# A change to a kernel

A Trainium2 kernel in Tile. Each change is traced through the code before it is run; then its result is given, and at the end why.

## The inputs

From the reference program:

~~~python
D_MODEL = 1024
BATCH = 1
SEQ = 512
DEPTH = 1
GLA_HEADS = 4
GLA_DK = 64
GLA_DV = 128
GLA_LOWRANK = 16
GLA_TAU = 16.0
GLA_CHUNK = 64
MOBA_HEADS = 8
MOBA_DH = 64
MOBA_BLOCK = 256
MOBA_TOPK = 3
MOBA_QCHUNK = 128
REL_BUCKETS = 32
REL_MAX_DIST = 128
MEM_LEN = 256
MEM_HEADS = 4
MEM_DH = 128
N_GROUPS = 4
EXPERTS_PER_GROUP = 8
N_EXPERTS = N_GROUPS * EXPERTS_PER_GROUP
TOPK_IN_GROUP = 2
D_EXPERT = 512
MOE_BLOCK = 128
EPS = 1e-6
GLA_QK = GLA_HEADS * GLA_DK
GLA_V = GLA_HEADS * GLA_DV
MOBA_W = MOBA_HEADS * MOBA_DH
MEM_W = MEM_HEADS * MEM_DH
IN_SPLITS = (GLA_QK, GLA_QK, GLA_V, GLA_V, GLA_LOWRANK, MOBA_W, MOBA_W, MOBA_W, D_MODEL, D_MODEL)
D_IN = sum(IN_SPLITS)
SPLIT_POINTS = tuple(sum(IN_SPLITS[:i + 1]) for i in range(len(IN_SPLITS) - 1))
kernel_name = 'hybrid_gla_moba_hmoe_block'
_drawn_inputs = setup_inputs
def setup_inputs(seed: int = 0) -> dict:
    key = jax.random.key(seed)
    ks = jax.random.split(key, 26)
    f32 = jnp.float32
    L = DEPTH
    def nrm(k, shape, scale):
        return jax.random.normal(k, shape, f32) * scale
    def gain(k, shape):
        return 1.0 + 0.02 * jax.random.normal(k, shape, f32)
    return {
        'x': nrm(ks[0], (BATCH, SEQ, D_MODEL), 1.0),
        'mem': nrm(ks[1], (BATCH, MEM_LEN, D_MODEL), 1.0),
        'g_mem': gain(ks[2], (D_MODEL,)),
        'rel_bias': nrm(ks[3], (REL_BUCKETS, MOBA_HEADS), 0.5),
        'g_mix': gain(ks[4], (L, D_MODEL)),
        'w_in': nrm(ks[5], (L, D_MODEL, D_IN), D_MODEL ** -0.5),
        'w_alpha_up': nrm(ks[6], (L, GLA_LOWRANK, GLA_QK), GLA_LOWRANK ** -0.5),
        'b_alpha': nrm(ks[7], (L, GLA_QK), 0.1),
        'g_gla_head': gain(ks[8], (L, GLA_HEADS, GLA_DV)),
        'w_proj_gla': nrm(ks[9], (L, GLA_V, D_MODEL), GLA_V ** -0.5),
        'w_proj_moba': nrm(ks[10], (L, MOBA_W, D_MODEL), MOBA_W ** -0.5),
        'w_out': nrm(ks[11], (L, D_MODEL, D_MODEL), D_MODEL ** -0.5),
        'g_cross': gain(ks[12], (L, D_MODEL)),
        'w_cq': nrm(ks[13], (L, D_MODEL, MEM_W), D_MODEL ** -0.5),
        'w_ckv': nrm(ks[14], (L, D_MODEL, 2 * MEM_W), D_MODEL ** -0.5),
        'w_co': nrm(ks[15], (L, MEM_W, D_MODEL), MEM_W ** -0.5),
        'g_moe': gain(ks[16], (L, D_MODEL)),
        'w_router_group': nrm(ks[17], (L, D_MODEL, N_GROUPS), D_MODEL ** -0.5),
        'b_router_group': nrm(ks[18], (L, N_GROUPS), 0.01),
        'w_router_expert': nrm(ks[19], (L, D_MODEL, N_EXPERTS), D_MODEL ** -0.5),
        'b_router_expert': nrm(ks[20], (L, N_EXPERTS), 0.01),
        'w_exp_gate': nrm(ks[21], (L, N_EXPERTS, D_MODEL, D_EXPERT), D_MODEL ** -0.5),
        'w_exp_up': nrm(ks[22], (L, N_EXPERTS, D_MODEL, D_EXPERT), D_MODEL ** -0.5),
        'w_exp_down': nrm(ks[23], (L, N_EXPERTS, D_EXPERT, D_MODEL), D_EXPERT ** -0.5),
        'g_final': gain(ks[24], (D_MODEL,)),
    }
def setup_inputs(seed=0):
    import zlib
    import numpy as np
    out = dict(_drawn_inputs(seed))
    spreads = {}
    factors = {'g_mem': 6.391,
     'g_gla_head': 3.826,
     'g_cross': 8.0,
     'b_router_group': 22.688,
     'b_router_expert': 26.8,
     'g_final': 8.145,
     'g_moe': 8.0}
    for name, (base, spread) in spreads.items():
        noise = np.random.default_rng([zlib.crc32(name.encode()), seed]).standard_normal(out[name].shape)
        drawn = base * np.exp(spread * noise) if base else spread * noise
        out[name] = __import__('jax').numpy.asarray(drawn.astype(out[name].dtype))
    for name, factor in factors.items():
        out[name] = (out[name] * factor).astype(out[name].dtype)
    return out
~~~

## The kernel

This version passes the check below. Parts that the changes do not touch are left out, as marked.

~~~python
import math
from contextlib import ExitStack
from itertools import islice
import numpy as np
import concourse.bass as bass
import concourse.tile as tile
from concourse import mybir
from concourse._compat import with_exitstack
F32 = mybir.dt.float32
F32R = mybir.dt.float32r
BF16 = mybir.dt.bfloat16
I16 = mybir.dt.int16
I32 = mybir.dt.int32
U8 = mybir.dt.uint8
U32 = mybir.dt.uint32
AF = mybir.ActivationFunctionType
ALU = mybir.AluOpType
AX = mybir.AxisListType
P = 128
T = 512
NT = T // P
D = 1024
KD = D // P
NE = 32
CAP = 64
ESTR = 512
NX = (2 * T) // CAP
MASKED = -1.0e30
LOWEST = -3.0e38
EPS = 1e-6
def _t5_buckets():
    n = np.arange(256)
    nf = np.maximum(n, 1).astype(np.float32)
    large = 16 + (np.log(nf / np.float32(16)) / np.float32(math.log(8.0)) * np.float32(16)).astype(np.int32)
    large = np.minimum(large, 31)
    return np.where(n < 16, n, large)
def _shape_constants():
    p = np.arange(P)
    tri = ((p[:, None] <= p[None, :]) & (p[:, None] // 64 == p[None, :] // 64)).astype(np.float32)
    upper = (p[:, None] < p[None, :]).astype(np.float32)
    jcode = np.array([ESTR * e + s for e in range(4) for s in range(CAP)], np.int16).view(np.float32)
    e512 = np.arange(NE, dtype=np.float32) * ESTR
    row = np.concatenate([jcode, e512, np.arange(NE, dtype=np.float32), np.arange(NX, dtype=np.float32)])
    keep = np.concatenate(
        [np.eye(P, dtype=np.float32), np.tile(row, (P, 1)), (p % CAP).astype(np.float32)[:, None]], axis=1
    )
    onehot = np.zeros((P, 256), np.float32)
    bucket = _t5_buckets()
    for u in range(256):
        onehot[bucket[255 - u], u] += 1.0
        onehot[31, u] -= 1.0
    early = np.concatenate([tri, upper, onehot], axis=1)
    return np.ascontiguousarray(keep), np.ascontiguousarray(early)
C_KEEP, C_EARLY = _shape_constants()
def bcast_rows(ap, n):
    return bass.AP(tensor=ap.tensor, offset=ap.offset, ap=[[0, P], [1, n]])
@with_exitstack
def block_kernel(ctx, tc, x, mem, g_mem, rel_bias, g_mix, w_in, w_alpha_up, b_alpha, g_gla_head, w_proj_gla,
                 w_proj_moba, w_out, g_cross, w_cq, w_ckv, w_co, g_moe, w_router_group, b_router_group,
                 w_router_expert, b_router_expert, w_exp_gate, w_exp_up, w_exp_down, g_final, c_keep, c_early,
                 out):
    nc = tc.nc
    V, S, G, PE, SY = nc.vector, nc.scalar, nc.gpsimd, nc.tensor, nc.sync
# ... lines 64 to 67 left out
    cp = ctx.enter_context(tc.tile_pool(name="cp", bufs=1))
    bp = ctx.enter_context(tc.tile_pool(name="bp", bufs=NB))
    mp = ctx.enter_context(tc.tile_pool(name="mp", bufs=MB))
    sp = ctx.enter_context(tc.tile_pool(name="sp", bufs=4))
    pp = ctx.enter_context(tc.tile_pool(name="pp", bufs=8, space=bass.MemoryType.PSUM))
    dp = ctx.enter_context(tc.tile_pool(name="dp", bufs=1, space=bass.MemoryType.DRAM))
    ctx.enter_context(tc.manual_schedule(engines=MANUAL))
    def blk(name, shape, dt=F32):
        return bp.tile([P] + list(shape), dt, tag="b", name=name)
    packed = []
    def med(name, shape, dt=F32, parts=P):
        if packed and name in ("oha", "hid"):
            return packed[0](shape)
        return mp.tile([parts] + list(shape), dt, tag="m", name=name)
    def small(name, shape, dt=F32):
        few = math.prod(shape) <= 8
        return sp.tile([P] + list(shape), dt, tag="few" if few else f"s_{name}", name=name, bufs=NS if few else 1)
    def ps(name, shape, parts=P):
        return pp.tile([parts] + list(shape), F32, tag="p", name=name)
    def cut(b):
        at = [0]
        def take(shape, dt=F32):
            size = math.prod(shape) * mybir.dt.size(dt) // 4
            o, at[0] = at[0], at[0] + size
            ap = b[:, o:at[0]]
            if dt != F32:
                ap = ap.bitcast(dt)
            return ap.rearrange("p (a b) -> p a b", b=shape[-1]) if len(shape) > 1 else ap
        return take
    def rows2(name, n, w=T, dt=F32):
        per = 1024 // w
        b = [blk(f"{name}{i}", [per, w], dt) for i in range(-(-n // per))]
        return [b[k // per][:, k % per, :] for k in range(n)]
    def hilo(name, n=KD, w=T):
        return rows2(name + "h", n, w, F32R), rows2(name + "l", n, w, F32R)
    def f(ap):
        return ap.bitcast(F32)
    def mm3(o, lh, ll, rh, rl, first, last):
        PE.matmul(o, lh, rh, start=first, stop=False)
        PE.matmul(o, lh, rl, start=False, stop=False)
        PE.matmul(o, ll, rh, start=False, stop=last)
    def mm(o, l, r, first=True, last=True, **kw):
        PE.matmul(o, l, r, start=first, stop=last, **kw)
    def tcol(t):
        return slice(t * P, (t + 1) * P)
    marks = set()
    def weave(main, fill):
        for req in main:
            if isinstance(req, str):
                while req not in marks:
                    next(fill)
            else:
                while req > 0:
                    step = next(fill, None)
                    if step is None:
                        break
                    req -= step
    def drain(*gens):
        for g in gens:
            for _ in g:
                pass
    def steps(g, n):
        for _ in range(n):
            next(g, None)
    def chain(*gens):
        for g in gens:
            yield from g
    plan, loaded, ready, used = [], [], [], [0]
    def wview(w):
        return w.rearrange("(k p) n -> p k n", p=P)
    def add_feat(w, c0, nt):
        for i in range(nt):
            plan.append((wview(w)[:, :, c0 + i * P:c0 + (i + 1) * P], KD, P))
    def add_rows(w, c0, n, kparts=(4, 4)):
        kk = 0
        for kn in kparts:
            plan.append((wview(w)[:, kk:kk + kn, c0:c0 + n], kn, n))
            kk += kn
# ... lines 146 to 166 left out
    for c in range(2):
        for q in range(2):
            plan.append((wview(w_co)[:, 2 * q:2 * q + 2, 512 * c:512 * c + 512], 2, 512))
    def split(hi, lo, src, eng=V):
        S.activation(hi, src, AF.Copy)
        eng.tensor_tensor(lo, src, f(hi), op=ALU.subtract)
    def wload(n):
        while len(loaded) < min(n, len(plan)):
            src, k, w = plan[len(loaded)]
            raw = blk("wraw", [k, w])
            SY.dma_start(raw, src)
            loaded.append(raw)
    def wsplit(n, eng=V):
        wload(n)
        while len(ready) < min(n, len(plan)):
            _, k, w = plan[len(ready)]
            hi, lo = blk("whi", [k, w], F32R), blk("wlo", [k, w], F32R)
            split(hi, lo, loaded[len(ready)], eng)
            ready.append((hi, lo))
    def wnext(k, n):
        i = used[0]
        assert plan[i][1:] == (k, n), (i, plan[i][1:], k, n)
        used[0] += 1
        wload(i + 1 + AHEAD)
        wsplit(i + 1 + SAHEAD)
        return ready[i]
    keep = cp.tile([P, C_KEEP.shape[1]], F32, name="keep")
    x_in = [blk(f"xi{t}", [D]) for t in range(NT)]
    g_row = bp.tile([1, D], F32, tag="b", name="g_row")
# ... lines 196 to 205 left out
    ident = keep[:, 0:128]
# ... lines 207 to 211 left out
    first, route = cut(blk("first", [D])), cut(blk("route", [D]))
# ... lines 213 to 220 left out
    neghalf = cp.tile([P, 4], F32, name="neghalf")
    ones_c = cp.tile([P, 1], BF16, name="ones_c")
# ... lines 223 to 230 left out
    def keep_warm(n):
        o = ps("warm", [P])
        for _ in range(n):
            mm(o, ones_b, ones_b)
# ... lines 235 to 238 left out
        g_ps = ps("gb_ps", [512])
# ... lines 240 to 255 left out
    def norm_rows(rows, gain):
        return scaled_rows(rows, rms_scale(rows), gain)
    def scaled_rows(rows, r, gain):
        xr = blk("xr", [D])
        V.scalar_tensor_tensor(xr, rows, r, gain, op0=ALU.mult, op1=ALU.mult)
        return xr
    class Feat:
        def __init__(self, name, n=KD, w=T):
            self.per = 1024 // w
            self.hb = [blk(f"{name}h{i}", [self.per, w], F32R) for i in range(n // self.per)]
            self.lb = [blk(f"{name}l{i}", [self.per, w], F32R) for i in range(n // self.per)]
            self.hi = [self.hb[k // self.per][:, k % self.per, :] for k in range(n)]
            self.lo = [self.lb[k // self.per][:, k % self.per, :] for k in range(n)]
        def put(self, k0, cols, src):
            parts = [((k0 + j) // self.per, src[:, j:j + self.per, :]) for j in range(0, src.shape[1], self.per)]
            for b, part in parts:
                S.activation(self.hb[b][:, :, cols], part, AF.Copy)
            for b, part in parts:
                V.tensor_tensor(self.lb[b][:, :, cols], part, f(self.hb[b][:, :, cols]), op=ALU.subtract)
    def to_feat(xr, dst, t, between=lambda: None):
        for h in range(2):
            if h:
                between()
            t_ps = ps("tps", [4, P])
            for j in range(4):
                PE.transpose(t_ps[:, j, :], xr[:, (4 * h + j) * P:(4 * h + j + 1) * P], ident)
            dst.put(4 * h, tcol(t), t_ps)
    def feat(o, wh, wl, xh, xl, us=0.65):
        nk = len(xh)
        for k in range(nk):
            mm3(o, wh[:, k, :], wl[:, k, :], xh[k], xl[k], k == 0, k == nk - 1)
            yield us
    def in_feat(n, evac, src, mark=None, w=T):
        for i in range(n):
            wh, wl = wnext(KD, P)
            o = ps("fo", [w])
            yield from feat(o, wh, wl, src.hi, src.lo, 0.65 * w / T)
            evac(i, o)
        marks.add(mark)
    def in_rows(n, evac, src, nt=NT, mark=None):
        acc = [ps(f"ro{t}", [n]) for t in range(nt)]
# ... lines 297 to 313 left out
    V.tensor_tensor_reduce(out=junk[:, 1], in0=x_in[0][:, 512:], in1=x_in[0][:, 512:], scale=1.0 / D, scalar=EPS,
                           op0=ALU.mult, op1=ALU.add, accum_out=ssq[:, 1:2])
# ... lines 316 to 332 left out
    used[0] = 5
# ... lines 334 to 365 left out
    tbd = dp.tile([8, P, 384], F32, name="tbd")
    tbias = []
    def load_bias():
        SY.dma_start(tbd, tb.rearrange("h (a u) -> h a u", a=1).to_broadcast([8, P, 384]))
        tbias.extend(rows2("tbias", 8, 256))
        tap = tbd[:, :, :]
        for h in range(8):
            SY.dma_start(tbias[h], bass.AP(tensor=tap.tensor, offset=tap.offset + 127 + P * 384 * h,
                                           ap=[[383, P], [1, 256]]))
    kmT, qmT, vm = [], [], []
    halves = slice(0, 64), slice(64, 128)
    def keys(i, o):
        hl = rows2(f"km{i}", 4, dt=F32R)
        for a, own in enumerate(halves):
# ... lines 380 to 383 left out
        for a, own in enumerate(halves):
# ... lines 385 to 388 left out
        for a, own in enumerate(halves):
# ... lines 390 to 393 left out
    def queries(i, o):
        rows = rows2(f"qm{i}", 2, dt=F32R)
        for a, own in enumerate(halves):
            S.activation(rows[a][own], o[own], AF.Copy, scale=0.125)
        for a, own in enumerate(halves):
            V.scalar_tensor_tensor(rows[a][halves[1 - a]], o[own], 0.125, f(rows[a][own]), op0=ALU.mult,
                                   op1=ALU.subtract)
            qmT.append(rows[a])
    def project():
        yield from in_feat(2, lambda i, o: S.activation(qk[2 + i], o, AF.Copy), hT)
        yield from in_feat(2, lambda i, o: S.activation(qk[i], o, AF.Copy, scale=0.125), hT, mark="qk")
        for j in range(2):
            yield from in_rows(256, lambda t, o: S.activation(vg[t][:, 256 * j:256 * j + 256], o, AF.Copy), hT)
        marks.add("v")
        yield from in_feat(4, keys, hT)
        yield from in_feat(4, queries, hT)
        vm.extend(rows2("vm", NT))
        for j in range(2):
            yield from in_rows(256, lambda t, o: S.activation(vm[t][:, 256 * j:256 * j + 256], o, AF.Copy), hT)
    gla_out = []
    def gla():
# ... lines 415 to 443 left out
        def c3(ap):
            return ap.rearrange("p (c t) -> p c t", t=64)
# ... lines 446 to 497 left out
        for t in range(NT):
            G.tensor_tensor(rg[t], rg[t], ghb, op=ALU.mult)
        def finish(t, ot):
            t_ps = ps("ogt", [4, P])
            for h in range(4):
                PE.transpose(t_ps[:, h, :], ot[:, h, :], ident)
            og.put(0, tcol(t), t_ps)
# ... lines 505 to 544 left out
    def gates():
        for z in (zg, zm):
            z.extend(rows2("z", 8))
            yield from in_feat(8, lambda i, o: S.activation(z[i], o, AF.Copy), hT)
    def moba():
        def scores(hp, i):
            L = (i + 1) * P
# ... lines 552 to 575 left out
        def normalise(i, res):
            for pr, sm in res:
                if i > 1:
                    V.tensor_tensor(sm[:, 0:1], sm[:, 0:1], sm[:, 1:2], op=ALU.add)
                ri = small("ri", [1])
                V.reciprocal(ri, sm[:, 0:1])
                V.tensor_scalar(pr[:, 0:(i + 1) * P], pr[:, 0:(i + 1) * P], ri, None, op0=ALU.mult)
        def transposed(i, res):
            pts = []
            for pr, _ in res:
                t_ps = ps("ptp", [i + 1, P])
                for j in range(i + 1):
                    PE.transpose(t_ps[:, j, :], pr[:, tcol(j)], ident)
                pt = med("pt", [i + 1, P])
                S.activation(pt, t_ps, AF.Copy)
                pts.append(pt)
            return pts
        def values(hp, i, pts, o_ps):
            for j in range(i + 1):
                for half in range(2):
                    h = 2 * hp + half
                    sl = slice(64 * half, 64 * half + 64)
                    mm(o_ps[sl, tcol(i)], vm[j][:, h * 64:(h + 1) * 64], pts[half][:, j, :], j == 0, j == i,
                       skip_group_check=True)
        items = [(hp, i) for hp in range(4) for i in range(NT)]
        prev, o_ps = None, {}
        def finish(hp, i, pts):
            if i == 0:
                o_ps[hp] = ps("mo_ps", [T])
            values(hp, i, pts, o_ps[hp])
            if i == NT - 1:
                split(om.hi[hp], om.lo[hp], o_ps[hp])
# ... lines 608 to 654 left out
    def out_half(c):
        wos = [wnext(2, 512) for q in range(4)]
        def part(o, t, ks):
            for k in ks:
                mm3(o, mT.hi[k][:, tcol(t)], mT.lo[k][:, tcol(t)], wos[k // 2][0][:, k % 2, :],
                    wos[k // 2][1][:, k % 2, :], k == 0, k == KD - 1)
# ... lines 661 to 689 left out
    def queries(h, o):
        split(qc[0][h], qc[1][h], o)
        if h == 1:
            S.activation(small("warm", [1]), neghalf[:, 0:1], AF.Exp)
        wsplit(used[0] + QW[h])
# ... lines 695 to 707 left out
    gcol = cp.tile([P, KD], F32, name="gcol")
# ... lines 709 to 714 left out
    gfeat = cp.tile([P, KD], F32, name="gfeat")
    V.tensor_copy(gfeat.rearrange("p (q j) -> p j q", j=2), gps2)
    V.tensor_tensor(wr, wr, gcol.rearrange("p (k a) -> p k a", a=1).to_broadcast([P, KD, 40]), op=ALU.mult)
    SC = 1.0 / math.sqrt(128.0)
# ... lines 719 to 723 left out
    def c_scores(t):
        sc_c[t] = [ps("cs_ps", [2, 256]) for hh in range(2)]
        for h in range(4):
            mm3(sc_c[t][h // 2][:, h % 2, :], qc[0][h][:, tcol(t)], qc[1][h][:, tcol(t)], kc[0][:, h, :], kc[1][:, h, :],
                True, True)
# ... lines 729 to 740 left out
    def c_normalise(t):
        for pr, sm in pr_c[t]:
            ri = small("ri2", [2])
            V.reciprocal(ri, sm)
            for a in range(2):
                V.tensor_scalar(pr[:, a, :], pr[:, a, :], ri[:, a:a + 1], None, op0=ALU.mult)
    def c_transpose(t):
        pt_c[t] = ptc = blk("ptc", [4, 2, P])
        for hh, (pr, _) in enumerate(pr_c.pop(t)):
            t_ps = ps("ptc_ps", [4, P])
            for a in range(2):
                for j in range(2):
                    PE.transpose(t_ps[:, 2 * a + j, :], pr[:, a, tcol(j)], ident)
            S.activation(ptc[:, 2 * hh:2 * hh + 2].rearrange("p a j q -> p (a j) q"), t_ps, AF.Copy)
    def c_values(t):
        ptc = pt_c.pop(t)
        o_ps = ps("co_ps", [4, P])
        for h in range(4):
            for j in range(2):
                mm(o_ps[:, h, :], vc[:, j, tcol(h)], ptc[:, h, j, :], j == 0, j == 1)
        oc[t] = med("och", [4, P], F32R), med("ocl", [4, P], F32R)
        split(*oc[t], o_ps)
# ... lines 763 to 775 left out
    def c_residual(t, c):
        xs = x_sb[t][:, 512 * c:512 * c + 512]
        V.tensor_tensor(xs, x2o.pop((t, c)), xs, op=ALU.add)
        junk = med("sqj", [512])
        S.activation(junk, xs, AF.Square, scale=1.0 / math.sqrt(D), accum_out=ssq[t][:, c:c + 1])
    def c_feat(t, h):
        t_ps = ps("hx_ps", [4, P])
        for j in range(4):
            PE.transpose(t_ps[:, j, :], x_sb[t][:, (4 * h + j) * P:(4 * h + j + 1) * P], ident)
        S.activation(hx[t][:, 4 * h:4 * h + 4, :], t_ps, AF.Copy)
    def c_logits(t):
        l_ps = ps("l_ps", [40])
        for k in range(KD):
            mm(l_ps, hx[t][:, k, :], wr[:, k, :], k == 0, k == KD - 1)
        V.scalar_tensor_tensor(lg[:, t, :], l_ps, r2[t], rbias, op0=ALU.mult, op1=ALU.add)
    def c_scale(t):
        ms = small("ms", [1])
        V.scalar_tensor_tensor(ms, ssq[t][:, 0:1], EPS, ssq[t][:, 1:2], op0=ALU.add, op1=ALU.add)
        r2[t] = small("rr", [1])
        G.tensor_tensor(r2[t], ms, neghalf[:, 0:1], op=ALU.pow)
    def paired(x):
        return x.rearrange("a (q p j) -> a q j p", p=P, j=2)
    def c_high(t):
        S.activation(xrh[t].rearrange("a (q j p) -> a q j p", p=P, j=2), paired(x_sb[t]), AF.Copy, scale=r2[t])
    def c_low(t):
        for q in range(KD // 2):
            h = slice(2 * q * P, 2 * (q + 1) * P)
            lo, hi = (x[t][:, h].rearrange("a (j p) -> a j p", j=2) for x in (xrl, xrh))
            V.scalar_tensor_tensor(lo, x_sb[t][:, h].rearrange("a (p j) -> a j p", j=2), r2[t], f(hi), op0=ALU.mult,
                                   op1=ALU.subtract)
    def load_gate_up(e):
        for q in range(4):
            for w in (w_exp_gate, w_exp_up):
                b = blk("we", [2, 512])
                SY.dma_start(b, wexp(w, e, 2 * q, 2 * q + 2))
                yield b
    def load_down(e):
        for q in range(4):
            b = blk("we", [D])
            SY.dma_start(b.rearrange("p (k n) -> p k n", k=1), wexp(w_exp_down, e, q, q + 1))
            yield b
    experts = [chain(load_gate_up(e), load_down(e)) for e in range(NE)]
    blocks = [[] for _ in range(NE)]
    eloads = [0]
    def eload(n):
        while eloads[0] < min(n, 12 * NE):
            e = eloads[0] // 12
            blocks[e].append(next(experts[e]))
            eloads[0] += 1
    def wexp(w, e, k0, k1):
        rows = w[0][e] if isinstance(e, int) else w[0][e].rearrange("a k n -> (a k) n")
        return rows[k0 * P:k1 * P, :].rearrange("(p k) n -> p k n", p=P)
    def rt(name, shape, dt=F32):
        return cp.tile([P] + list(shape), dt, name="rt_" + name)
    def bc(ap, shape):
        return ap.to_broadcast([P] + shape)
    gl = lg[:, :, 0:4]
    top = [route([NT, 8]) for i in range(3)]
    gm, m1, m2 = (m[:, :, 0:1] for m in top)
    OH = [route([NT, NE]) for i in range(2)]
    OHb = rt("OHb", [NT, NE], BF16)
    code = rt("code", [NT, 2])
    def first_max(i, vals, t):
        V.max(top[i][:, t, :], vals)
        at = small("at", [8], U32)
        V.max_index(at, top[i][:, t, :], vals)
        pos = small("pos", [1])
        V.tensor_copy(pos, at[:, 0:1])
        return pos
# ... lines 845 to 856 left out
    def c_code(t):
        rk_ps = ps("rk_ps", [NE])
        mm(rk_ps, ones_b, e4, True, False)
        for s in range(t):
            mm(rk_ps, ones_b, OHb[:, s, :], False, False)
        mm(rk_ps, upper, OHb[:, t, :], False, True)
        for i in range(2):
            junk = small("rkj", [NE])
            V.tensor_tensor_reduce(out=junk, in0=rk_ps, in1=OH[i][:, t, :], scale=1.0, scalar=0.0, op0=ALU.mult,
                                   op1=ALU.add, accum_out=code[:, t, i:i + 1])
    def tile_hots(oh, rel, t, ns, a=None):
        a = med("oha", [ns]) if a is None else a
        V.tensor_scalar(a, jc[:, 0:ns], rel[:, t, 0:1], None, op0=ALU.is_equal)
        V.scalar_tensor_tensor(oh[:, t, :], jc[:, 0:ns], rel[:, t, 1:2], a, op0=ALU.is_equal, op1=ALU.add)
    def c_gather_part(t, kk, q):
        for a in range(2):
            mm(g0[kk][:, a, :], (xrh, xrl)[q][t][:, tcol(2 * kk + a)], oh[:, t, :], t == 0 and a == 0 and q == 0,
               t == NT - 1 and q == 1, skip_group_check=True)
    def c_gather(t, kks=range(KD // 2)):
        for kk in kks:
            if t == 0:
                g0[kk] = ps("g_ps", [2, 4 * CAP])
            for q in range(2):
                if not (t == NT - 1 and q == 0):
                    c_gather_part(t, kk, q)
            if t == NT - 1:
                k = 2 * kk
                S.activation(xT[k], g0[kk][:, 0, :], AF.Copy, scale=gfeat[:, k:k + 1])
                V.tensor_scalar(xT[k + 1], g0[kk][:, 1, :], gfeat[:, k + 1:k + 2], None, op0=ALU.mult)
    ge, gs, ex, den = (route([NT, n]) for n in (4, 1, 1, 1))
    wts = rt("wts", [NT, 2])
    sid = rt("sid", [NE])
    cw = []
    def c_weights():
        V.tensor_tensor(ge, gl, bc(gm, [NT, 4]), op=ALU.subtract)
        V.tensor_tensor(ex, m2, m1, op=ALU.subtract)
        S.activation(ge, ge, AF.Exp)
        S.activation(ex, ex, AF.Exp)
        V.tensor_reduce(gs, ge, axis=AX.X, op=ALU.add)
        V.scalar_tensor_tensor(den, ex, 1.0, gs, op0=ALU.add, op1=ALU.mult)
        V.reciprocal(wts[:, :, 0:1], den)
        V.tensor_tensor(wts[:, :, 1:2], wts[:, :, 0:1], ex, op=ALU.mult)
        V.tensor_scalar(sid, e512, pslot, None, op0=ALU.add)
    def c_bcast():
        cw.extend((med("codes", [2, T], I16), blk("wts", [2, T])))
        for q, src in enumerate((code, wts)):
            for i in range(2):
                b_ps = ps("cb_ps", [T])
                for t in range(NT):
                    PE.transpose(b_ps[:, tcol(t)], bc(src[:, t, i:i + 1], [P]), ident)
                S.activation(cw[q][:, i, :], b_ps, AF.Copy)
                yield
    g0, oh = {}, blk("oh", [NT, 4 * CAP], F32R)
    xT = rows2("xT", KD, 4 * CAP)
# ... lines 911 to 920 left out
    wco.extend(wnext(2, 512) for _ in range(2))
# ... lines 922 to 926 left out
    wco.extend(wnext(2, 512) for _ in range(2))
# ... lines 928 to 978 left out
    def spill_list():
        ct_ps = ps("ct_ps", [NE])
        for t in range(NT):
            mm(ct_ps, ones_b, OHb[:, t, :], t == 0, t == NT - 1)
        extra = rt("extra", [NE])
        V.tensor_scalar(extra, ct_ps, float(CAP), None, op0=ALU.is_gt)
        for j in range(2, T // CAP):
            V.scalar_tensor_tensor(extra, ct_ps, float(CAP * j), extra, op0=ALU.is_gt, op1=ALU.add)
        yield
        cum = [rt(f"cum{i}", [NE]) for i in range(2)]
        V.tensor_copy(cum[0], extra)
        for j in range(5):
            src, dst, w = cum[j % 2], cum[(j + 1) % 2], 1 << j
            V.tensor_copy(dst[:, 0:w], src[:, 0:w])
            V.tensor_tensor(dst[:, w:NE], src[:, w:NE], src[:, 0:NE - w], op=ALU.add)
        cum = cum[1]
        yield
        le = med("le", [NX, NE])
        cum_b = bc(cum.rearrange("p (a n) -> p a n", a=1), [NX, NE])
        V.tensor_tensor(le, cum_b, bc(ix.rearrange("p (x a) -> p x a", a=1), [NX, NE]), op=ALU.is_le)
        xe = rt("xe", [NX])
        V.tensor_reduce(xe, le, axis=AX.X, op=ALU.add)
        yield
        V.tensor_tensor(le, cum_b, le, op=ALU.mult)
        xb = rt("xb", [NX])
        V.tensor_reduce(xb, le, axis=AX.X, op=ALU.max)
        yield
        V.tensor_tensor(xb, ix, xb, op=ALU.subtract)
        V.tensor_scalar(xb, xb, 1.0, float(CAP), op0=ALU.add, op1=ALU.mult)
        V.scalar_tensor_tensor(xb, xe, float(ESTR), xb, op0=ALU.mult, op1=ALU.add)
        xi = rt("xi", [1 + NX], I32)
        V.tensor_copy(xi[:, 0:1], cum[:, NE - 1:NE])
        V.tensor_scalar(xi[:, 1:1 + NX], xe, float(NE - 1), None, op0=ALU.min)
        spilled.extend((xi, xb))
    def group_hots(g):
        rel = small("rel", [NT, 2])
        V.tensor_scalar(rel, code, -float(4 * ESTR * g), None, op0=ALU.add)
        oh = blk("oh", [NT, 4 * CAP], F32R)
        for t in range(NT):
            tile_hots(oh, rel, t, 4 * CAP)
        return oh
    def gather(oh, xT, ns):
        for k in range(KD):
            o = ps("g_ps", [ns])
            for t in range(NT):
                for q, src in enumerate((xrh, xrl)):
                    mm(o, src[t][:, tcol(k)], oh[:, t, :], t == 0 and q == 0, t == NT - 1 and q == 1)
            S.activation(xT[k], o, AF.Copy, scale=gfeat[:, k:k + 1])
            yield
    def slot_rows(codes):
        ot = med("ot", [T], F32R)
        oa = ps("oa", [T])
        V.tensor_scalar(oa, cw[0][:, 0, :], codes, None, op0=ALU.is_equal)
        V.scalar_tensor_tensor(ot, cw[0][:, 1, :], codes, oa, op0=ALU.is_equal, op1=ALU.add)
        ws = small("ws", [2])
        for i in range(2):
            V.scalar_tensor_tensor(oa, cw[0][:, i, :], codes, cw[1][:, i, :], op0=ALU.is_equal, op1=ALU.mult,
                                   accum_out=ws[:, i:i + 1])
        V.tensor_tensor(ws[:, 0:1], ws[:, 0:1], ws[:, 1:2], op=ALU.add)
        return ot, ws
    def gate_up(g_ps, k, xk, w):
        for c in range(2):
            for q in range(2):
                mm(g_ps[64 * c:64 * c + 64, q, :], xk, w[2 * (k // 2) + q][:, k % 2, 256 * c:256 * c + 256],
                   k == 0 and q == 0, k == KD - 1, skip_group_check=True)
    def hidden(g_ps, ws):
        hid = med("hid", [4, P])
        row = hid[:, 0:2, :].rearrange("p a b -> p (a b)")
        S.activation(row, g_ps[:, 0, :], AF.Silu)
        V.scalar_tensor_tensor(row, row, ws[:, 0:1], g_ps[:, 1, :], op0=ALU.mult, op1=ALU.mult)
        return hid
    def hidden_t(hid):
        t_ps = ps("ht_ps", [2, P])
        for a in range(2):
            PE.transpose(t_ps[:, a, :], hid[:, a, :], ident)
        S.activation(hid[:, 2:4, :], t_ps, AF.Copy)
        return hid[:, 2:4, :]
    def down(hid_t, w):
        y_ps = [ps("y_ps", [512]) for c in range(2)]
        for ft in range(4):
            for c in range(2):
                mm(y_ps[c][64 * c:64 * c + 64], hid_t[:, ft % 2, 64 * (ft // 2):64 * (ft // 2) + 64],
                   w[8 + ft][:, 512 * c:512 * c + 512], ft == 0, ft == 3, skip_group_check=True)
        ys = [med("ys", [512], F32R) for c in range(2)]
        for c in range(2):
            ho, lo = slice(64 * c, 64 * c + 64), slice(64 - 64 * c, 128 - 64 * c)
            S.activation(ys[c][ho], y_ps[c][ho], AF.Copy)
            V.tensor_tensor(ys[c][lo], y_ps[c][ho], f(ys[c][ho]), op=ALU.subtract)
        return ys
    def combine(ot, ys):
        for t in range(NT):
            for c in range(2):
                o = ps("c_ps", [512])
                mm(o, ot[:, tcol(t)], ys[c])
                xs = x_sb[t][:, 512 * c:512 * c + 512]
                V.tensor_tensor(xs, o, xs, op=ALU.add)
                yield t, c
    def overflow(xi, xb):
        n_extra = nc.values_load(xi[0:1, 0:1], min_val=0, max_val=NX - 1,
                                 skip_runtime_bounds_check_because="2 T assignments fill fewer than NX whole blocks")
        with tc.For_i(0, n_extra, 1, iteration_sync='staggered') as i:
            e = nc.sync.value_load(xi[0:1, bass.ds(i + 1, 1)], min_val=0, max_val=NE - 1)
            packed.append(cut(blk("loop", [D])))
            w = list(load_gate_up(bass.ds(e, 1)))
            base = small("base", [1])
            V.tensor_copy(base, xb[:, bass.ds(i, 1)])
            rel = small("relx", [NT, 2])
            V.tensor_scalar(rel, code, base, None, op0=ALU.subtract)
            codes = small("codes", [1])
            V.tensor_tensor(codes, pslot, base, op=ALU.add)
            oh, part, xT = blk("oh", [NT, CAP], F32R), med("oha", [CAP]), rows2("xT", KD, CAP)
            for t in range(NT):
                tile_hots(oh, rel, t, CAP, part)
            drain(gather(oh, xT, CAP))
            ot, ws = slot_rows(codes)
            g_ps = ps("gu_ps", [2, 256])
            for k in range(KD):
                gate_up(g_ps, k, xT[k], w)
            w += load_down(bass.ds(e, 1))
            drain(combine(ot, down(hidden_t(hidden(g_ps, ws)), w)))
            packed.clear()
    acc = {}
    def x_half(t, c):
        return x_sb[t][:, 512 * c:512 * c + 512]
    def preload(parts):
        for t, c in parts:
            acc[t, c] = ps("c_ps", [512])
            mm(acc[t, c], ident, x_half(t, c), True, False)
    bcast, slot, spill = c_bcast(), None, spill_list()
    comb, gat = iter(()), iter(())
    xT_next, oh_next = None, None
    for e in range(NE):
        w = blocks[e]
        if e == SPILL_AT:
            drain(comb)
            eload(12 * e + PRE[4])
            overflow(*spilled)
        eload(12 * e + 12 + PRE[3 if e < 4 else 5][e % 4])
        if e % 4 == 0 and e:
            xT = xT_next
        g_ps = ps("gu_ps", [2, 256])
        s0 = (e % 4) * CAP
        for k in range(KD):
            gate_up(g_ps, k, xT[k][:, s0:s0 + CAP], w)
            if e == 0 and k >= BC_AT:
                next(bcast, None)
                if k == BC_AT + 3:
                    slot = slot_rows(sid[:, 0:1])
            if e == NE - 1:
                steps(comb, LAST_COMB[k])
            elif k >= KD - COMB[e % 4][0]:
                next(comb, None)
        if e % 4 == GAT_AT and e + 4 - GAT_AT < NE:
            xT_next = rows2("xT", KD, 4 * CAP)
            gat = gather(oh_next, xT_next, 4 * CAP)
        hid = hidden(g_ps, slot[1])
        last = iter(PRELOAD if e == NE - 1 else ())
        if e == NE - 1:
            drain(comb)
        steps(comb, COMB[e % 4][1])
        preload(islice(last, LAST_PRE[0]))
        steps(gat, GATS[e % 4][0])
        hid_t = hidden_t(hid)
        drain(comb)
        preload(islice(last, LAST_PRE[1]))
        steps(gat, GATS[e % 4][1])
        ot = slot[0]
        if e + 1 < NE:
            slot = slot_rows(sid[:, e + 1:e + 2])
        ys = down(hid_t, w)
        preload(last)
        comb = combine(ot, ys)
        if e % 4 == OH_AT and e + 4 - OH_AT < NE:
            oh_next = group_hots(e // 4 + 1)
        if e >= 4:
            next(spill, None)
    gf = blk("gf", [D])
    SY.dma_start(gf, bcast_rows(g_final, D))
    x3, ssq = {}, [small("ss2", [2]) for t in range(NT)]
    def last_product(t, c):
        o = acc.get((t, c)) or ps("c_ps", [512])
        mm(o, ot[:, tcol(t)], ys[c], (t, c) not in acc)
        x3[t, c] = o
    def last_sum(t, c):
        if (t, c) not in acc:
            xs = x_half(t, c)
            V.tensor_tensor(xs, x3[t, c], xs, op=ALU.add)
            x3[t, c] = xs
    def square(t, c):
        S.activation(blk("sqj", [512]), x3[t, c], AF.Square, scale=1.0 / math.sqrt(D), accum_out=ssq[t][:, c:c + 1])
    def scale(t):
        ms = small("ms", [1])
        V.scalar_tensor_tensor(ms, ssq[t][:, 0:1], EPS, ssq[t][:, 1:2], op0=ALU.add, op1=ALU.add)
        r = small("rr", [1])
        G.tensor_tensor(r, ms, neghalf[:, 0:1], op=ALU.pow)
        return r
    def finish(t, c, r):
        gain = gf[:, 512 * c:512 * c + 512]
        o = xg.get((t, c))
        if o:
            S.activation(o, o, AF.Copy, scale=r)
        else:
            o = blk("xo", [512])
            V.scalar_tensor_tensor(o, x3[t, c], r, gain, op0=ALU.mult, op1=ALU.mult)
        SY.dma_start(out[tcol(t), 512 * c:512 * c + 512], o)
    xg = {}
    for c in range(2):
# ... lines 1186 to 1210 left out
    for t in (2, 3):
        for c in range(2):
            finish(t, c, r[t])
OH_AT, GAT_AT, GATS = 1, 2, ((0, 0), (0, 0), (2, 2), (2, 2))
COMB = ((3, 3), (3, 3), (5, 2), (5, 2))
LAST_COMB, LAST_PRE = (0, 0, 2, 2, 2, 2, 0, 0), (1, 1)
PRELOAD = (0, 0), (0, 1), (1, 0), (1, 1)
ON_POOL = ()
MEM_AT, WOS = (0, 1), {5: 4, 6: 4}
LATE = [], [], range(4)
BC_AT = 2
GF = (2.0, 8.0)
KDUP = "SV"
QW = (0, 3, 4, 4)
NB = 48
WARM = (14, 12)
SPILL_AT = 28
AHEAD, SAHEAD = 4, 2
FILL = (4, 3), (5, 3), (5, 4), (5, 4)
MANUAL = None
PRE = (8, 16, 16, (22, 20, 18, 16), 12, (15, 15, 15, 13))
MB = 6
NS = 24
_INS = ['x', 'mem', 'g_mem', 'rel_bias', 'g_mix', 'w_in', 'w_alpha_up', 'b_alpha', 'g_gla_head', 'w_proj_gla',
        'w_proj_moba', 'w_out', 'g_cross', 'w_cq', 'w_ckv', 'w_co', 'g_moe', 'w_router_group', 'b_router_group',
        'w_router_expert', 'b_router_expert', 'w_exp_gate', 'w_exp_up', 'w_exp_down', 'g_final']
_OUTS = [((1, 512, 1024), 'float32')]
def kernel(**inputs):
    import concourse.bacc as _bacc
    import concourse.tile as _tile
    from concourse.bass_utils import run_bass_kernel_spmd as _run
    nc = _bacc.Bacc("TRN2", target_bir_lowering=False, num_devices=1)
    arrays, args = {}, []
    named = [(name, np.ascontiguousarray(inputs[name])) for name in _INS]
    for name, a in named + [("c_keep", C_KEEP), ("c_early", C_EARLY)]:
        arrays[f"in_{name}_dram"] = a
        args.append(nc.dram_tensor(f"in_{name}_dram", a.shape, mybir.dt.from_np(a.dtype), kind="ExternalInput").ap())
    for i, (shape, dtype) in enumerate(_OUTS):
        dt = mybir.dt.from_np(np.dtype(dtype))
        args.append(nc.dram_tensor(f"out_{i}_dram", shape, dt, kind="ExternalOutput").ap())
    with _tile.TileContext(nc) as tc:
# ... lines 1252 to 1255 left out
~~~

## The check

Each version is built for the chip and then run in the instruction-level simulator with its race detector on. The run must end, and the outputs must be finite and agree with the reference within bounds. A version can fail by a data race, a semaphore race, a deadlock, NaN or inf, wrong values, a read of memory that it has not written, or a refusal by the build. The simulator fills memory that was never written with NaN and refuses most reads of bytes that still belong to an earlier tile. Tile gives a tile its slot at its first write; tiles of one tag take their slots in the order in which the code first writes them, while other ready work may be reordered; a deadlock over slots is found when the kernel is built.

## Change 1, to the kernel above

~~~diff
--- before.py
+++ after.py
@@ -42,7 +42,7 @@
     e512 = np.arange(NE, dtype=np.float32) * ESTR
     row = np.concatenate([jcode, e512, np.arange(NE, dtype=np.float32), np.arange(NX, dtype=np.float32)])
     keep = np.concatenate(
-        [np.eye(P, dtype=np.float32), np.tile(row, (P, 1)), (p % CAP).astype(np.float32)[:, None]], axis=1
+        [np.eye(P, dtype=np.float32), np.tile(row, (P, 1)), (ESTR * (p // CAP) + p % CAP).astype(np.float32)[:, None]], axis=1
     )
     onehot = np.zeros((P, 256), np.float32)
     bucket = _t5_buckets()
@@ -74,10 +74,7 @@
     ctx.enter_context(tc.manual_schedule(engines=MANUAL))
     def blk(name, shape, dt=F32):
         return bp.tile([P] + list(shape), dt, tag="b", name=name)
-    packed = []
     def med(name, shape, dt=F32, parts=P):
-        if packed and name in ("oha", "hid"):
-            return packed[0](shape)
         return mp.tile([parts] + list(shape), dt, tag="m", name=name)
     def small(name, shape, dt=F32):
         few = math.prod(shape) <= 8
@@ -814,13 +811,22 @@
             b = blk("we", [D])
             SY.dma_start(b.rearrange("p (k n) -> p k n", k=1), wexp(w_exp_down, e, q, q + 1))
             yield b
-    experts = [chain(load_gate_up(e), load_down(e)) for e in range(NE)]
     blocks = [[] for _ in range(NE)]
     eloads = [0]
+    def load_pairs():
+        for p in range(NE // 2):
+            pair = 2 * p, 2 * p + 1
+            for loads, n in ((load_gate_up, 2), (load_down, 1)):
+                each = [loads(e) for e in pair]
+                for q in range(4):
+                    for e, load in zip(pair, each):
+                        for b in islice(load, n):
+                            blocks[e].append(b)
+                            yield
+    pair_loads = load_pairs()
     def eload(n):
         while eloads[0] < min(n, 12 * NE):
-            e = eloads[0] // 12
-            blocks[e].append(next(experts[e]))
+            next(pair_loads)
             eloads[0] += 1
     def wexp(w, e, k0, k1):
         rows = w[0][e] if isinstance(e, int) else w[0][e].rearrange("a k n -> (a k) n")
@@ -1025,51 +1031,52 @@
                     mm(o, src[t][:, tcol(k)], oh[:, t, :], t == 0 and q == 0, t == NT - 1 and q == 1)
             S.activation(xT[k], o, AF.Copy, scale=gfeat[:, k:k + 1])
             yield
-    def slot_rows(codes):
-        ot = med("ot", [T], F32R)
-        oa = ps("oa", [T])
-        V.tensor_scalar(oa, cw[0][:, 0, :], codes, None, op0=ALU.is_equal)
-        V.scalar_tensor_tensor(ot, cw[0][:, 1, :], codes, oa, op0=ALU.is_equal, op1=ALU.add)
-        ws = small("ws", [2])
-        for i in range(2):
-            V.scalar_tensor_tensor(oa, cw[0][:, i, :], codes, cw[1][:, i, :], op0=ALU.is_equal, op1=ALU.mult,
+    def slot_rows(codes, n=P):
+        ot, oa = med("ot", [T], F32R)[0:n], med("oa", [T])[0:n]
+        c0, c1 = (cw[0][0:n, i, :] for i in range(2))
+        V.tensor_scalar(oa, c0, codes, None, op0=ALU.is_equal)
+        V.scalar_tensor_tensor(ot, c1, codes, oa, op0=ALU.is_equal, op1=ALU.add)
+        ws = small("ws", [2])[0:n]
+        for i, c in enumerate((c0, c1)):
+            V.scalar_tensor_tensor(oa, c, codes, cw[1][0:n, i, :], op0=ALU.is_equal, op1=ALU.mult,
                                    accum_out=ws[:, i:i + 1])
         V.tensor_tensor(ws[:, 0:1], ws[:, 0:1], ws[:, 1:2], op=ALU.add)
         return ot, ws
-    def gate_up(g_ps, k, xk, w):
+    def gate_up(gu, k, xk, ws):
+        for q in range(2):
+            for x, w, own in zip(xk, ws, halves):
+                mm(gu[q][own], x, w[2 * (k // 2) + q][:, k % 2, :], k == 0, k == KD - 1, skip_group_check=True)
+    def hidden(gu, ws, n=P):
+        hid = med("hid", [4, P])[0:n]
+        row = hid.rearrange("p a b -> p (a b)")
+        S.activation(row, gu[0][0:n], AF.Silu)
+        V.scalar_tensor_tensor(row, row, ws[:, 0:1], gu[1][0:n], op0=ALU.mult, op1=ALU.mult)
+        return hid
+    def hidden_t(hid, n=P):
+        t_ps = ps("ht_ps", [4, n])
+        for a in range(4):
+            PE.transpose(t_ps[:, a, :], hid[:, a, :], ident[0:n, 0:n])
+        hid_t = med("hid_t", [4, n])
+        S.activation(hid_t, t_ps, AF.Copy)
+        return hid_t
+    def down(y_ps, hid_t, ft, ws):
         for c in range(2):
-            for q in range(2):
-                mm(g_ps[64 * c:64 * c + 64, q, :], xk, w[2 * (k // 2) + q][:, k % 2, 256 * c:256 * c + 256],
-                   k == 0 and q == 0, k == KD - 1, skip_group_check=True)
-    def hidden(g_ps, ws):
-        hid = med("hid", [4, P])
-        row = hid[:, 0:2, :].rearrange("p a b -> p (a b)")
-        S.activation(row, g_ps[:, 0, :], AF.Silu)
-        V.scalar_tensor_tensor(row, row, ws[:, 0:1], g_ps[:, 1, :], op0=ALU.mult, op1=ALU.mult)
-        return hid
-    def hidden_t(hid):
-        t_ps = ps("ht_ps", [2, P])
-        for a in range(2):
-            PE.transpose(t_ps[:, a, :], hid[:, a, :], ident)
-        S.activation(hid[:, 2:4, :], t_ps, AF.Copy)
-        return hid[:, 2:4, :]
-    def down(hid_t, w):
-        y_ps = [ps("y_ps", [512]) for c in range(2)]
-        for ft in range(4):
-            for c in range(2):
-                mm(y_ps[c][64 * c:64 * c + 64], hid_t[:, ft % 2, 64 * (ft // 2):64 * (ft // 2) + 64],
-                   w[8 + ft][:, 512 * c:512 * c + 512], ft == 0, ft == 3, skip_group_check=True)
-        ys = [med("ys", [512], F32R) for c in range(2)]
+            for i, (w, own) in enumerate(zip(ws, halves)):
+                mm(y_ps[c][own], hid_t[:, ft, 64 * i:64 * i + 64], w[8 + ft][:, 512 * c:512 * c + 512], ft == 0,
+                   ft == 3, skip_group_check=True)
+    def rows_hilo(y_ps, n=P):
+        ys = [(med("yh", [512], F32R)[0:n], med("yl", [512], F32R)[0:n]) for c in range(2)]
         for c in range(2):
-            ho, lo = slice(64 * c, 64 * c + 64), slice(64 - 64 * c, 128 - 64 * c)
-            S.activation(ys[c][ho], y_ps[c][ho], AF.Copy)
-            V.tensor_tensor(ys[c][lo], y_ps[c][ho], f(ys[c][ho]), op=ALU.subtract)
+            split(*ys[c], y_ps[c][0:n])
         return ys
+    def product(o, ot, t, y, first=True):
+        for i in range(2):
+            mm(o, ot[:, tcol(t)], y[i], first and i == 0, i == 1)
     def combine(ot, ys):
         for t in range(NT):
             for c in range(2):
                 o = ps("c_ps", [512])
-                mm(o, ot[:, tcol(t)], ys[c])
+                product(o, ot, t, ys[c])
                 xs = x_sb[t][:, 512 * c:512 * c + 512]
                 V.tensor_tensor(xs, o, xs, op=ALU.add)
                 yield t, c
@@ -1078,8 +1085,6 @@
                                  skip_runtime_bounds_check_because="2 T assignments fill fewer than NX whole blocks")
         with tc.For_i(0, n_extra, 1, iteration_sync='staggered') as i:
             e = nc.sync.value_load(xi[0:1, bass.ds(i + 1, 1)], min_val=0, max_val=NE - 1)
-            packed.append(cut(blk("loop", [D])))
-            w = list(load_gate_up(bass.ds(e, 1)))
             base = small("base", [1])
             V.tensor_copy(base, xb[:, bass.ds(i, 1)])
             rel = small("relx", [NT, 2])
@@ -1090,13 +1095,18 @@
             for t in range(NT):
                 tile_hots(oh, rel, t, CAP, part)
             drain(gather(oh, xT, CAP))
-            ot, ws = slot_rows(codes)
-            g_ps = ps("gu_ps", [2, 256])
+            ot, ws = slot_rows(codes[0:CAP], CAP)
+            gu, w, load = [ps("gu_ps", [512]) for q in range(2)], [], load_gate_up(bass.ds(e, 1))
             for k in range(KD):
-                gate_up(g_ps, k, xT[k], w)
-            w += load_down(bass.ds(e, 1))
-            drain(combine(ot, down(hidden_t(hidden(g_ps, ws)), w)))
-            packed.clear()
+                if k % 2 == 0:
+                    w.extend(islice(load, 2))
+                gate_up(gu, k, xT[k:k + 1], [w])
+            hid_t = hidden_t(hidden(gu, ws, CAP), CAP)
+            y_ps, load = [ps("y_ps", [512]) for c in range(2)], load_down(bass.ds(e, 1))
+            for ft in range(4):
+                w.extend(islice(load, 1))
+                down(y_ps, hid_t, ft, [w])
+            drain(combine(ot, rows_hilo(y_ps, CAP)))
     acc = {}
     def x_half(t, c):
         return x_sb[t][:, 512 * c:512 * c + 512]
@@ -1104,60 +1114,65 @@
         for t, c in parts:
             acc[t, c] = ps("c_ps", [512])
             mm(acc[t, c], ident, x_half(t, c), True, False)
+    NP = NE // 2
     bcast, slot, spill = c_bcast(), None, spill_list()
     comb, gat = iter(()), iter(())
-    xT_next, oh_next = None, None
-    for e in range(NE):
-        w = blocks[e]
-        if e == SPILL_AT:
-            drain(comb)
-            eload(12 * e + PRE[4])
+    xT_next = None
+    for p in range(NP):
+        w = blocks[2 * p:2 * p + 2]
+        used = 24 * p
+        if p == NP - 1:
+            eload(12 * NE)
             overflow(*spilled)
-        eload(12 * e + 12 + PRE[3 if e < 4 else 5][e % 4])
-        if e % 4 == 0 and e:
+        eload(used + DEPTH)
+        if p % 2 == 0 and p:
             xT = xT_next
-        g_ps = ps("gu_ps", [2, 256])
-        s0 = (e % 4) * CAP
+        gu = [ps("gu_ps", [512]) for q in range(2)]
+        s0 = (p % 2) * P
         for k in range(KD):
-            gate_up(g_ps, k, xT[k][:, s0:s0 + CAP], w)
-            if e == 0 and k >= BC_AT:
+            gate_up(gu, k, [xT[k][:, s0 + CAP * i:s0 + CAP * i + CAP] for i in range(2)], w)
+            if k % 2:
+                eload(used + DEPTH + 2 * (k + 1))
+            if p == 0 and k >= BC_AT:
                 next(bcast, None)
                 if k == BC_AT + 3:
                     slot = slot_rows(sid[:, 0:1])
-            if e == NE - 1:
+                    oh_next = group_hots(1)
+            if p == NP - 1:
                 steps(comb, LAST_COMB[k])
-            elif k >= KD - COMB[e % 4][0]:
-                next(comb, None)
-        if e % 4 == GAT_AT and e + 4 - GAT_AT < NE:
+        if p % 2 == 0 and p + 2 < NP:
             xT_next = rows2("xT", KD, 4 * CAP)
             gat = gather(oh_next, xT_next, 4 * CAP)
-        hid = hidden(g_ps, slot[1])
-        last = iter(PRELOAD if e == NE - 1 else ())
-        if e == NE - 1:
-            drain(comb)
-        steps(comb, COMB[e % 4][1])
-        preload(islice(last, LAST_PRE[0]))
-        steps(gat, GATS[e % 4][0])
+        hid = hidden(gu, slot[1])
+        last = iter(PRELOAD if p == NP - 1 else ())
+        gs = 4 if p + 2 < NP else 0
+        steps(gat, min(gs, 1))
+        steps(comb, 2 if gs else 4)
         hid_t = hidden_t(hid)
+        for i in range(3):
+            steps(gat, min(gs, 1))
+            steps(comb, 2)
         drain(comb)
-        preload(islice(last, LAST_PRE[1]))
-        steps(gat, GATS[e % 4][1])
         ot = slot[0]
-        if e + 1 < NE:
-            slot = slot_rows(sid[:, e + 1:e + 2])
-        ys = down(hid_t, w)
-        preload(last)
+        if p + 1 < NP:
+            slot = slot_rows(sid[:, 2 * p + 2:2 * p + 3])
+        if p % 2 and p + 3 < NP:
+            oh_next = group_hots((p + 3) // 2)
+        if p >= 2:
+            next(spill, None)
+        y_ps = [ps("y_ps", [512]) for c in range(2)]
+        for ft in range(4):
+            down(y_ps, hid_t, ft, w)
+            eload(used + DEPTH + 16 + 2 * (ft + 1))
+            preload(islice(last, 1))
+        ys = rows_hilo(y_ps)
         comb = combine(ot, ys)
-        if e % 4 == OH_AT and e + 4 - OH_AT < NE:
-            oh_next = group_hots(e // 4 + 1)
-        if e >= 4:
-            next(spill, None)
     gf = blk("gf", [D])
     SY.dma_start(gf, bcast_rows(g_final, D))
     x3, ssq = {}, [small("ss2", [2]) for t in range(NT)]
     def last_product(t, c):
         o = acc.get((t, c)) or ps("c_ps", [512])
-        mm(o, ot[:, tcol(t)], ys[c], (t, c) not in acc)
+        product(o, ot, t, ys[c], (t, c) not in acc)
         x3[t, c] = o
     def last_sum(t, c):
         if (t, c) not in acc:
@@ -1211,9 +1226,7 @@
     for t in (2, 3):
         for c in range(2):
             finish(t, c, r[t])
-OH_AT, GAT_AT, GATS = 1, 2, ((0, 0), (0, 0), (2, 2), (2, 2))
-COMB = ((3, 3), (3, 3), (5, 2), (5, 2))
-LAST_COMB, LAST_PRE = (0, 0, 2, 2, 2, 2, 0, 0), (1, 1)
+LAST_COMB = (0, 0, 0, 2, 0, 2, 0, 0)
 PRELOAD = (0, 0), (0, 1), (1, 0), (1, 1)
 ON_POOL = ()
 MEM_AT, WOS = (0, 1), {5: 4, 6: 4}
@@ -1224,12 +1237,12 @@
 QW = (0, 3, 4, 4)
 NB = 48
 WARM = (14, 12)
-SPILL_AT = 28
+DEPTH = 30
 AHEAD, SAHEAD = 4, 2
 FILL = (4, 3), (5, 3), (5, 4), (5, 4)
 MANUAL = None
-PRE = (8, 16, 16, (22, 20, 18, 16), 12, (15, 15, 15, 13))
-MB = 6
+PRE = (8, 16, 16)
+MB = 13
 NS = 24
 _INS = ['x', 'mem', 'g_mem', 'rel_bias', 'g_mix', 'w_in', 'w_alpha_up', 'b_alpha', 'g_gla_head', 'w_proj_gla',
         'w_proj_moba', 'w_out', 'g_cross', 'w_cq', 'w_ckv', 'w_co', 'g_moe', 'w_router_group', 'b_router_group',
@@ -1239,7 +1252,7 @@
     import concourse.bacc as _bacc
     import concourse.tile as _tile
     from concourse.bass_utils import run_bass_kernel_spmd as _run
-    nc = _bacc.Bacc("TRN2", target_bir_lowering=False, num_devices=1)
+    nc = _bacc.Bacc("TRN2", target_bir_lowering=False, num_devices=1, dynamic_dma_scratch_size=1024)
     arrays, args = {}, []
     named = [(name, np.ascontiguousarray(inputs[name])) for name in _INS]
     for name, a in named + [("c_keep", C_KEEP), ("c_early", C_EARLY)]:
~~~

### Trace

1. Hunks in order.
 - `keep`: the last column becomes `ESTR * (p // CAP) + p % CAP`, read as `pslot`.
 - `packed` leaves `med`; all `med` tiles take tag "m".
 - `load_pairs` replaces `experts`; `eload` counts blocks in pair order (tag "b").
 - `slot_rows`, `gate_up`, `hidden`, `hidden_t`, `down`, `rows_hilo`, `product`, `combine`: two experts on partitions 0-63 and 64-127; `oa` moves from PSUM to tag "m"; gate and up get a bank each.
 - `overflow`: weights are loaded in the middle of the body, with operands of 64 partitions.
 - The main loop runs over 16 pairs; the `drain(comb)` before `overflow` goes.
 - `last_product` uses `product`.
 - Constants: `DEPTH = 30`, `MB` 6 to 13, scratch 1024.

2. Slot codes. `V.tensor_scalar(sid, e512, pslot, None, op0=ALU.add)`: column 0 is s on partitions 0-63 and 512 + s on 64-127, which are experts 0 and 1. Column 14 (p=7) gives 7168 + s and 7680 + s, experts 14 and 15. Column 30 (p=15) gives 15360 + s and 15872 + s. The fetch `sid[:, 2 * p + 2:2 * p + 3]` steps by pairs. In `overflow`, `codes[0:CAP]` takes only partitions 0-63, where the added term is 0. Codes stay below 16384, inside int16. The lines that define `pslot` are left out, so any other use of it there is not seen.

3. Load order. `load_pairs` appends, for each q, two blocks to expert 2p and then two to 2p+1; after 16 of these come 4 × 2 down blocks. That makes 24 yields per pair and 384 in all, equal to `12 * NE`. Inside one expert the list is gate q, up q, ..., then down 0-3. `w[2 * (k // 2) + q]` and `w[8 + ft]` index exactly that. `eload(used + DEPTH)` gives 24p + 30, at least the 24 of the pair, so no list is short. `used = 24 * p` rebinds the list that `wnext` reads. Does a later `wnext` break? The last printed calls are the `wco.extend` lines, before the loop, and the plan ends with `w_co`. No printed caller remains.

4. Slots of tag "b" (48). Held through the loop: `x_sb` 4, `xrh` 4, `xrl` 4, and `xT` 2.
 - p=0, first `eload(30)`: 30 + 14 = 44. After k=1, four weight blocks have had their last read and `eload(34)` brings the weights back to 30. The same holds at k=3, 5 and 7 (38, 42, 46 loaded; 8, 12, 16 spent).
 - `wts` at k=4 adds 1 and `oh` at k=5 adds 1: 46. `xT_next` gets its first block on the first gather step: 47. Its second block is first written on the fifth step, at p=1.
 - Down at p=0: ft=0 spends 2 and `eload(48)` adds 2; 47 holds to `eload(54)`.
 - p=1, k loop: 30 + 12 + 1 + 2 + 1 + 1 = 47. The old `xT` ends with k=7, before gather step 5 needs another block.
 - At p=1 the eighth gather step comes before `oh_next = group_hots(2)`, so only one `oh` is live.
 - p=14: the loads clamp at 384 and nothing is gathered.
 By the same inventory, the old loop had 34 + 14 = 48 at e=0. The peak stays below 48.

5. `overflow` at p=15 in tag "b": weights 24, rows 12, `wts` 1, `xT` 2 make 39. The body needs `oh` 1 and `xT` 1 (`per` is 16 for width 64), leaving 7. `w.extend(islice(load, 2))` at even k adds two; both are last read at k+1. The down blocks come singly. Seven suffice. `w[0..1]` exist before k=0, `w[6..7]` before k=6, and `w[8+ft]` before each `down`.

6. The missing drain. Is pair 14's product lost or short of slots? `comb` holds `ot` and four `ys` tiles, written before the loop and read afterwards. Its additions to `x_sb` commute with those of the overflow. It is stepped 2 + 2 at k=3 and k=5, then 4 after `hidden`: eight, and `drain(comb)` follows. `preload` runs only in the down loop, after that, so `ident` times `x_half` reads completed rows. Tag "m" during `overflow`: codes 1, pending 5, next `ot` 1, which is 7. Body peak: `ot` 1 plus `ys` 4, total 12 of 13. The earlier body point `ot`, `hid`, `hid_t` is 10.

7. Tag "m" in a normal pair: codes, `ot`, pending 5, `hid`, `hid_t` make 9. After the drain: codes, two `ot`, `hid_t`, `ys` 4, possibly `le`: 9. That fits 13. At p=0 four `next(bcast)` calls at k=2..5 finish both rows of codes and weights before `slot_rows` at k=5. The spill list runs at p=2..6, well before p=15.

8. PSUM. `gu[q][own]` is one bank per q. Each half starts its own group with `k == 0`. The Trainium skill's PSUM page makes the cleared region the bank times the quadrants written; partitions 0-63 and 64-127 are different quadrants, so neither half clears the other. `y_ps[c][own]` is the same. K is 128 for both halves, so the row tile does not differ. `product` opens with `first and i == 0` and closes at i=1; over a preloaded bank it never restarts. Banks at the end: `y_ps` 2 plus `acc` 4 is six of eight, as in the old loop.

9. Operands.
 - `hidden` gives the `V` op one PSUM input, `gu[1]`; `split` has one as well. `slot_rows` has all its SBUF inputs starting at partition 0, so the staggered loop has no pair of SBUF inputs in different quadrants.
 - `PE.transpose(t_ps[:, a, :], hid[:, a, :], ident[0:n, 0:n])` with n=64 maps [64, 128] to [128, 64]; `t_ps` is [P, 4, 64].
 - The overflow product has K=64 on both sides (`ot[0:64]`, `yh[0:64]`), all rows written. `hid_t[:, ft, 64 * i:...]` uses only i=0 there.
 - The old stacked hi and lo rows with a doubled `ot` become two products with one `ot`; the sum is the same.

10. Gather schedule. Group g is one-hot coded at p=0 (k=5) for g=1, else at odd p as (p+3)//2, ending with 7 at p=11. It is gathered over p=2g-2 and 2g-1, four steps each, and used at p=2g. The last, g=7, uses p=12 and 13, then serves 14 and 15. `s0` is 0 or 128.

11. SBUF bytes. The largest "m" tile is 2048 bytes (`le`, `hid`, codes), so seven more slots add 14336. Scratch falling from the skill's 16 KiB to 1024 frees 15360, if the argument is bytes per partition. Sums: 48 × 4096 + 13 × 2048 = 223232, against about 228,200 with the scratch at 1024, leaving about 5,000 for `cp` and `sp`. The old version had about 212,800 - 208896, about 3,900, for the same pools, and no new small tag is over 8 elements, so they fit. The printed DMAs are all issued on `SY`, which keeps no descriptor ring in that scratch; a DMA from gpsimd in the left-out lines is not seen.

12. Weighing. No printed line gives wrong values, a slot cycle or an unwritten read. The riskiest new access is the in-loop weight load into reused "b" slots with pair 14's combine still pending; the counts of 39 plus at most 9, and 12 of 13, close it. What remains uncertain is the reduced scratch and the left-out final lines. The forecast is a pass.

Verdict before the run: it passes the check (chance of passing: 80 in 100).

### Result

The version deadlocked.

~~~text
DeadlockException: Deadlock detected!
Tile oha_8120 (needed by I-8092, BassTileLoopBlock from kernel.py::1086) is waiting for a slot of tag 'm' of pool 'mp' (bufs=13); only 7 of that tag's slots are held (by codes_5029, ot_7889, ot_8047, yh_8077, yh_8079, yl_8078, yl_8080), but this control-flow block can't start until as many are free as its body uses.
If the tiles on a line above must be live at the same time, raise bufs= for their tag or give some of them another tag.
  line 1264, in kernel: with _tile.TileContext(nc) as tc:
~~~

## Trying a fix

The loop block wants tag `m` slots for its whole body before it starts; `oha_8120` is its first such tile. The body names nine: `oha`, `ot`, `oa`, `hid`, `hid_t`, two `yh`, two `yl`. Seven of 13 are held: `codes_5029`, pair 14's `ot_7889` with its four `yh`/`yl`, and pair 15's `ot_8047`. The five of pair 14 are read by `comb`, whose steps now stand after `overflow(*spilled)`, so they never free. Deleting `drain(comb)` set this off; step 6 counted a rolling peak. The drain can return; more slots would cost SBUF. The same slip likely waits in tag `b`, which the message does not name: 39 held leaves nine, but the body names 12 weights, `oh` and `xT`, 14. Holding back pair 15's eight down blocks until after the loop leaves 17.

~~~diff
--- before.py
+++ after.py
@@ -814,4 +814,5 @@
     blocks = [[] for _ in range(NE)]
     eloads = [0]
+    load_cap = [12 * NE - 8]
     def load_pairs():
         for p in range(NE // 2):
@@ -826,5 +827,5 @@
     pair_loads = load_pairs()
     def eload(n):
-        while eloads[0] < min(n, 12 * NE):
+        while eloads[0] < min(n, load_cap[0]):
             next(pair_loads)
             eloads[0] += 1
@@ -1123,6 +1124,8 @@
         used = 24 * p
         if p == NP - 1:
-            eload(12 * NE)
+            drain(comb)
+            eload(load_cap[0])
             overflow(*spilled)
+            load_cap[0] = 12 * NE
         eload(used + DEPTH)
         if p % 2 == 0 and p:
~~~

With the drain, tag `m` holds only `codes` and `ot_8047`, so 11 slots are free for nine tiles. Tag `b` holds 31 and leaves 17 for 14; the eight late blocks bring it back to 39 after the loop, before `down` reads them. Load order and totals stay. PSUM has no pending product at the block. The remaining risk is a fault that the build error hid: the smaller scratch, the in-loop 64-partition operands, or left-out final lines. A pass is likely. Chance of passing: 83 in 100.

The patched version passed the check.

The run confirms that draining pair 14's combine and holding back eight loads let the build and the check pass; the patched version was not run on a chip. The patch cures the fault for the check. No run tested the drain without `load_cap`, so the shortage in tag "b" stays unproven. Given up are the combine's overlap with pair 15's gate and up products, where `LAST_COMB` now steps nothing, and the early loads of pair 15's down blocks.

## Why change 1 failed

The loop block of `overflow` is placed as one unit. The rule comes from the message: the block "can't start until as many are free as its body uses". The tiles live together in the body number about five, which would have fitted, so the count is likely of the tiles written, not of the live peak. It is presumably capped at the tag's slots, since even the first kernel's body writes more than eight PSUM tiles.

The first kernel drained first, leaving about two of six slots held. Its body wrote only `ot` and two `ys`, with `packed` taking `oha` and `hid`, and `oa` in PSUM.

On a chip. The build stops while the instructions are being ordered, so no program exists and nothing reaches a chip.

The trace in hindsight. Step 6 went wrong. It asked the right question about the missing drain and listed the seven held tiles correctly, but closed with "Body peak: `ot` 1 plus `ys` 4, total 12 of 13". It assumed that the reuse of freed slots inside the body lowers the number that must be free before the block can start. The old code's `packed` and `drain(comb)`, both removed, pointed to a need for slots at the loop's entry.

Step 5 made the same assumption for tag "b": "The down blocks come singly. Seven suffice." By its inventory nine slots are free at the entry against 14 blocks first written in the body. The message does not report this shortage, and no run met it alone; the patched version leaves 17 free. Step 12 rested on both sums, "39 plus at most 9, and 12 of 13", and its statement that no printed line gives a slot cycle is false.

To carry over. When tiles are added to the body of a Tile loop, or a drain before it is removed, count the tiles of each tag that the body writes and that hold no slot yet, presumably up to the number of slots that the tag has, against the slots free at its entry, and do not rely on the live peak inside it.
